# A change to a kernel

A Trainium2 kernel in Tile. Each change is traced through the code before it is run; then its result is given, and at the end why.

## The inputs

From the reference program:

~~~python
D_MODEL = 2048
BATCH = 1
SEQ = 256
DEPTH = 1
CHUNK = 64
HEAD_DIM = 128
N_HEADS_SB = 8
N_HEADS_CA = 8
W_SB = N_HEADS_SB * HEAD_DIM
W_CA = N_HEADS_CA * HEAD_DIM
LEFT_CHUNKS = 8
BAND = (LEFT_CHUNKS + 1) * CHUNK
REL_CLIP = 128
N_REL = REL_CLIP + CHUNK
Q_BLOCK = 128
D_FF = -(-8 * D_MODEL // (3 * 256)) * 256
D_PLE = 256
EPS = 1e-6
NEG = -1e30
IN_COLS = 3 * W_SB + 3 * W_CA + 2 * D_MODEL
kernel_name = "hybrid_stickbreak_chunkrel_block"
_drawn_inputs = setup_inputs
def setup_inputs(seed: int = 0) -> dict:
    key = jax.random.key(seed)
    ks = jax.random.split(key, 16)
    f32 = jnp.float32
    def w(k, shape, fan_in):
        return jax.random.normal(k, shape, f32) * fan_in ** -0.5
    def gain(k, shape):
        return 1.0 + 0.05 * jax.random.normal(k, shape, f32)
    return {
        "x": jax.random.normal(ks[0], (BATCH, SEQ, D_MODEL), f32),
        "p": jax.random.normal(ks[1], (DEPTH, BATCH, SEQ, D_PLE), f32),
        "w_in": w(ks[2], (DEPTH, D_MODEL, IN_COLS), D_MODEL),
        "w_sb_out": w(ks[3], (DEPTH, W_SB, D_MODEL), W_SB),
        "w_ca_out": w(ks[4], (DEPTH, W_CA, D_MODEL), W_CA),
        "w_mix_out": w(ks[5], (DEPTH, D_MODEL, D_MODEL), D_MODEL),
        "rel_bias": 0.3 * jax.random.normal(ks[6], (DEPTH, N_HEADS_CA, N_REL), f32),
        "g_mix": gain(ks[7], (DEPTH, D_MODEL)),
        "g_ffn": gain(ks[8], (DEPTH, D_MODEL)),
        "g_ple": gain(ks[9], (DEPTH, D_MODEL)),
        "g_final": gain(ks[10], (D_MODEL,)),
        "w_ffn_in": w(ks[11], (DEPTH, D_MODEL, 2 * D_FF), D_MODEL),
        "w_ffn_out": w(ks[12], (DEPTH, D_FF, D_MODEL), D_FF),
        "w_ple_in": w(ks[13], (DEPTH, D_PLE, D_MODEL), D_PLE),
        "w_ple_gate": w(ks[14], (DEPTH, D_MODEL, D_MODEL), D_MODEL),
    }
def setup_inputs(seed=0):
    import zlib
    import numpy as np
    out = dict(_drawn_inputs(seed))
    spreads = {}
    factors = {'g_ple': 7.021}
    for name, (base, spread) in spreads.items():
        noise = np.random.default_rng([zlib.crc32(name.encode()), seed]).standard_normal(out[name].shape)
        drawn = base * np.exp(spread * noise) if base else spread * noise
        out[name] = __import__('jax').numpy.asarray(drawn.astype(out[name].dtype))
    for name, factor in factors.items():
        out[name] = (out[name] * factor).astype(out[name].dtype)
    return out
~~~

## The kernel

This version passes the check below. Parts that the changes do not touch are left out, as marked.

~~~python
from collections import deque
from contextlib import ExitStack
import concourse.bass as bass
import concourse.tile as tile
from concourse import mybir
from concourse.masks import make_identity
from concourse._compat import with_exitstack
F32 = mybir.dt.float32
F32R = mybir.dt.float32r
AF = mybir.ActivationFunctionType
ALU = mybir.AluOpType
AX = mybir.AxisListType
PSUM = bass.MemoryType.PSUM
P = 128
S = 256
NT = 2
D = 2048
KD = D // P
HEADS = 8
W = HEADS * P
D_FF = 5632
D_PLE = 256
CHUNK = 64
REL_CLIP = 128
N_REL = REL_CLIP + CHUNK
EPS = 1e-6
NEG = -1e30
SCALE = P**-0.5
NB = 512
FB = 256
FF_BLOCKS = [12, 16, 16]
PAIRS = (2, 4, 6)
MIX_PAIRS = (4, 6)
RAW = 5
MORE = 2
X_LOADS = (3, 5, 6, 7)
@with_exitstack
def block_kernel(ctx: ExitStack, tc: tile.TileContext, x, p, w_in, w_sb_out, w_ca_out, w_mix_out,
# ... lines 39 to 45 left out
    cp = ctx.enter_context(tc.tile_pool(name="const", bufs=1))
    bp = ctx.enter_context(tc.tile_pool(name="big", bufs=1))
    wp = ctx.enter_context(tc.tile_pool(name="wts", bufs=1))
    dp = ctx.enter_context(tc.tile_pool(name="dram", bufs=1, space=bass.MemoryType.DRAM))
    ps_mm = ctx.enter_context(tc.tile_pool(name="ps_mm", bufs=4, space=PSUM))
    ps_ax = []
    def aux(name):
        pool, width, tag = ps_ax[-1]
        return pool.tile([P, width], F32, tag=tag, name=name)
    nc.scalar.preload_act_table_set("natural_log_exp_and_others")
    def const(name, shape, dt=F32):
        return cp.tile(shape, dt, tag=name, name=name)
    const("fill", [P, 40])
    T1 = bp.tile([P, KD, 2, S], F32R, tag="T1", name="T1")
    T2 = bp.tile([P, KD, 2, S], F32R, tag="T2", name="T2")
    x_ = bp.tile([P, NT, D], F32, tag="x", name="x")
    FP = bp.tile([P, 2, 2, 4, P], F32R, tag="FP", name="FP")
# ... lines 63 to 68 left out
    pin_d = dp.tile([P, NT, D], F32, tag="pin_d", name="pin_d")
    ext_d = dp.tile([P, HEADS, 384], F32, tag="ext_d", name="ext_d")
    gT = const("gT", [P, 48])
    rbc = const("rbc", [P, S])
    p2 = const("p2", [P, NT])
    r1 = {n: const(f"r1_{n}", [P, NT]) for n in ("mix", "ffn")}
    p2bc = const("p2bc", [P, S])
    rstd = {n: const(f"rstd_{n}", [P, NT]) for n in ("mix", "ffn", "ple")}
    sums = {n: const(f"sum_{n}", [P, NT, 4]) for n in ("mix", "ffn", "ple")}
    def square_sum(n, t, c, pool):
        jk = pool.tile([P, NB], F32, name="jk", **(dict(tag="af", bufs=2) if pool is late.get("pool") else dict(tag="jk", bufs=1)))
        nc.scalar.activation(jk, x_[:, t, c * NB : (c + 1) * NB], AF.Square, accum_out=sums[n][:, t, c : c + 1])
    def norm(n):
        ms = const(f"ms_{n}", [P, NT])
        nc.vector.tensor_reduce(out=ms, in_=sums[n], op=ALU.add, axis=AX.X)
        nc.vector.tensor_scalar(ms, ms, 1.0 / D, EPS, ALU.mult, ALU.add)
        return nc.gpsimd.tensor_tensor(rstd[n], ms, mhalf, ALU.pow)
    def broadcast(dst, src, pool):
        dg = pool.tile([P, S], F32, tag="dg", name="dg")
        for t in range(NT):
            nc.vector.tensor_scalar(dg[:, t * P : (t + 1) * P], ident, src[:, t : t + 1], None, ALU.mult)
        ps = aux("rps")
        nc.tensor.matmul(ps[:, :S], ones, dg, start=True, stop=True)
        nc.vector.tensor_copy(dst, ps[:, :S])
    def halve_rstd(n):
        bits = [t.bitcast(mybir.dt.int32) for t in (rstd[n], p2, r1[n])]
        nc.vector.tensor_scalar(bits[1], bits[0], 0x7F800000, None, ALU.bitwise_and)
        nc.vector.tensor_scalar(bits[2], bits[0], 0x007FFFFF, 0x3F800000, ALU.bitwise_and, ALU.bitwise_or)
    pieces = []
    tasks = deque()
    done = set()
    def run_task():
        name, fn = tasks.popleft()
        fn()
        if name is not None:
            done.add(name)
    def group(kind, wsrc, n0, kts, lhs, post, needs=lambda kt: None, row0=0, keep=None, after=None):
        ncol, nk = (NB, 2) if kind == "row" else (FB, 4)
        g = dict(kind=kind, post=post, lhs=lhs, ps=None, keep=keep, after=after)
        kts = list(kts)
        for j in range(0, len(kts), nk):
            part = kts[j : j + nk]
            r = (row0 + j) * P
            pieces.append(dict(
                g=g, kts=part, ncol=ncol, first=j == 0, last=j + nk >= len(kts),
                src=[wsrc[r : r + len(part) * P, n0 : n0 + ncol].rearrange("(k p) n -> p k n", p=P)],
                needs=[k for k in (needs(kt) for kt in part) if k is not None],
            ))
    def unit(wsrc, n0s, kts, lhs, forms, ext, slots, mid, post, needs, row0=0, pairs=PAIRS, alone=False, after=None):
        if not alone:
            state["unit"] = state.get("unit", -1) + 1
        pool = 0 if alone else state["unit"] % 2
        g = dict(kind="unit", post=post, mid=mid, slots=slots, after=after, lhs=lhs, keep=None, forms=forms, ext=ext, pool=pool,
                 side=None if alone else 1 - pool)
        kts = list(kts)
        taken = [j for j in pairs if j < len(kts) // 2 - 1]
        for i in range(len(kts) // 2):
            part = kts[2 * i : 2 * i + 2]
            r = (row0 + 2 * i) * P
            src = [wsrc[r : r + 2 * P, n0 : n0 + NB].rearrange("(k p) n -> p k n", p=P) for n0 in n0s]
            pc = dict(g=g, kts=part, ncol=NB, needs=[needs(kt) for kt in part])
            if i in taken:
                pieces.append(dict(pc, src=src, pair=True, first=i == taken[0], last=i == taken[-1]))
            else:
                for b in range(2):
                    pieces.append(dict(pc, src=[src[b]], block=b, first=i == 0, last=2 * i + 2 == len(kts)))
    def load_x(c):
        cs = slice(c * NB, (c + 1) * NB)
        dma_w.dma_start(x_[:, :, cs], xr[:, :, cs])
    def load_piece(src, ncol):
        state["ring"] += 1
        if state["more"] is not None and state["ring"] % (RAW + MORE) in (0, RAW // 2 + 1):
            raw = state["more"]()
        else:
            raw = wp.tile([P, 1024], F32, tag="raw", name="raw", bufs=RAW)
        n = src.shape[1] * ncol
        return raw[:, :n], raw[:, :n].rearrange("p (k n) -> p k n", n=ncol)
    def load(pc):
        at = state["loaded"]
# ... lines 148 to 160 left out
    def buffers(n):
        state["hl"] += 1
        i = state["hl"]
        out = []
        for tag in ("hi", "lo"):
            if i % 4 == 0 and state["fourth"] is not None:
                t = state["fourth"](tag)
            else:
                t = wp.tile([P, 1024], F32R, tag=tag, name=tag, bufs=3)
            out.append(t[:, :n])
        return out
    def minus(out, a, b):
        return nc.vector.tensor_tensor(out, a, b, ALU.subtract)
    def split(pc):
        for k in pc["needs"]:
            while k not in done:
                run_task()
        raws = pc.pop("raw")
        state["raw"] -= len(raws)
        if pc["g"]["kind"] == "unit" and len(raws) == 2:
            return split_pair(pc, *raws)
        raw, = raws
        n = raw.shape[1]
        if pc["g"]["keep"] is None:
            hi, lo = buffers(n)
        else:
            hi, lo = (t[:, pc["kts"][0] * pc["ncol"] :][:, :n] for t in pc["g"]["keep"])
        m = n // 2 if pc is pieces[0] else n
        for c in range(0, n, m):
            state["cast"] = nc.scalar.copy(hi[:, c : c + m], raw[:, c : c + m])
            pc["split"] = minus(lo[:, c : c + m], raw[:, c : c + m], hi.bitcast(F32)[:, c : c + m])
        pc["hi"] = hi.rearrange("p (k n) -> p k n", n=pc["ncol"])
        pc["lo"] = lo.rearrange("p (k n) -> p k n", n=pc["ncol"])
    def split_pair(pc, raw1, raw2):
        state["ext"] += 1
        rooms = pc["g"]["ext"]
        room = rooms[state["ext"] % len(rooms)]
        xl, xh = room[:, :1536], room[:, 1536:]
        xf = bp.tile([P, 1536], F32, tag="xf", name="xf")
# ... lines 200 to 211 left out
        minus(xl, xf, xh.bitcast(F32))
        pc["hi"], pc["lo"] = ([t[:, NB * i : NB * i + NB] for t, n in ((u, 2), (v, 2), (w, 3)) for i in range(n)]
                              for u, v, w in ((h1, h2, xh), (l1, l2, xl)))
    def three(ps, xh, xl, hi, lo, a, z):
        nc.tensor.matmul(ps, xh, hi, start=a, stop=False)
        nc.tensor.matmul(ps, xh, lo, start=False, stop=False)
        state["mm"] = nc.tensor.matmul(ps, xl, hi, start=False, stop=z)
    def row_products(ps, lhs, kt, t, hi, lo, a, z):
        three(ps, *(lhs[:, kt, c, t * P : (t + 1) * P] for c in range(2)), hi, lo, a, z)
    def pair_products(pc):
        g, (kt, kt2), lhs = pc["g"], pc["kts"], pc["g"]["lhs"]
        form = g["forms"](kt)
        hi, lo = pc["hi"], pc["lo"]
        a, z = pc["first"], pc["last"]
        if a:
            while tasks:
                run_task()
            if g["side"] is None:
                su = [aux(f"su{i}") for i in range(2)]
                g["sums"] = [t[:, o : o + 512] for t in su for o in (0, 512)]
            else:
                g["sums"] = [late["ps"][g["side"]].tile([P, 512], F32, tag="mm", name=f"su{i}") for i in range(4)]
        q1, q5, q6, q7 = g["sums"]
        c11, c21, c12, _ = g["ps"]
        def stationary(src):
            if isinstance(src, int):
                return form[:, 0, src, :], form[:, 1, src, :]
            k, t = src
            return tuple(lhs[:, k, c, t * P : (t + 1) * P] for c in range(2))
        for ps, x, w, own in ((q1, (kt, 0), 0, True), (c11, (kt2, 0), 1, False), (c12, 3, 3, False), (q5, 0, 2, True),
                              (q6, 1, 4, True), (q7, 2, 5, True), (c21, (kt2, 1), 6, False)):
            three(ps, *stationary(x), hi[w], lo[w], a and own, z and own)
        if z:
            g["mid"](g)
    def products(pc):
        g = pc["g"]
        if pc.get("pair"):
            pair_products(pc)
        elif g["kind"] == "unit":
            if pc["first"]:
                g["ps"] = g.get("ps", []) + [late["ps"][g["pool"]].tile([P, 512], F32, tag="mm", name=f"mm{t}") for t in range(2)]
            for i, kt in enumerate(pc["kts"]):
                a, z = pc["first"] and i == 0, pc["last"] and i == 1
                for t in range(2):
                    row_products(g["ps"][2 * pc["block"] + t], g["lhs"], kt, t, pc["hi"][:, i, :], pc["lo"][:, i, :], a, z)
            if g["after"] is not None and pc["block"] == 1:
                g["after"](pc["kts"])
            if pc["last"]:
                g["post"](g, pc["block"])
        elif pc is pieces[1]:
            with tc.issue_after(state["mm"].ins):
                group_products(pc)
        else:
            group_products(pc)
        del pc["hi"], pc["lo"]
    def group_products(pc):
        g = pc["g"]
        if pc["first"]:
            g["ps"] = [state["ps"].tile([P, 512], F32, tag="mm", name=f"mm{t}") for t in range(2)]
        hi, lo, lhs = pc["hi"], pc["lo"], g["lhs"]
        if pc is pieces[0]:
            for i, kt in enumerate(pc["kts"]):
                for c, w in ((0, hi), (1, hi), (0, lo)):
                    for t in range(2):
                        state["mm"] = nc.tensor.matmul(g["ps"][t], lhs[:, kt, c, t * P : (t + 1) * P], w[:, i, :],
                                                       start=i + c == 0 and w is hi, stop=i == 1 and w is lo)
        for i, kt in enumerate(pc["kts"] if pc is not pieces[0] else ()):
            a, z = pc["first"] and i == 0, pc["last"] and i == len(pc["kts"]) - 1
            for t in range(1 if g["keep"] is not None else 2):
                ps = g["ps"][t]
                if g["kind"] == "row":
                    row_products(ps, lhs, kt, t, hi[:, i, :], lo[:, i, :], a, z)
                else:
                    f = slice(t * P, (t + 1) * P)
                    nc.tensor.matmul(ps, hi[:, i, f], lhs[:, kt, :, :].rearrange("p c s -> p (c s)"),
                                     start=a, stop=False)
                    nc.tensor.matmul(ps[:, :S], lo[:, i, f], lhs[:, kt, 0, :], start=False, stop=z)
        if g["after"] is not None:
            g["after"](pc["kts"])
        if pc["last"]:
            g["post"](g["ps"])
            g["ps"] = None
    state = dict(loaded=0, split=0, at=0, raw=0, hl=0, ext=0, ps=ps_mm, fourth=None, ring=0, more=None)
    late = dict(ps=[ps_mm])
    started = {}
    def size(pc):
        return 0 if pc["g"]["keep"] is not None else len(pc["src"])
    def prefetch():
        while state["loaded"] < len(pieces) and state["raw"] + len(pieces[state["loaded"]]["src"]) <= RAW + (MORE if state["more"] is not None else 0):
            load(pieces[state["loaded"]])
            state["loaded"] += 1
        room = 2 if state["at"] < 4 + KD // 2 else 4 if state["fourth"] is not None else 3
        while state["split"] < state["loaded"] and state["split"] <= state["at"] + 3:
            pc = pieces[state["split"]]
            if state["split"] > state["at"] and sum(map(size, pieces[state["at"] : state["split"] + 1])) > room:
                break
            behind = [started["p"]]
            if pc["g"] is pieces[4]["g"]:
                behind += started.get(pc["kts"][0] - 2, [])
            with ExitStack() as order:
                for i in behind:
                    order.enter_context(tc.issue_after(i.ins))
                split(pc)
            state["split"] += 1
    def later(fn, n=3):
        for _ in range(n):
            tasks.append((None, lambda: None))
        tasks.append((None, fn))
    def flush(every=1, until=None, in_turn=False):
        while state["at"] < len(pieces) and (until is None or until not in done):
            pc = pieces[state["at"]]
            prefetch()
            products(pc)
            state["at"] += 1
            if tasks and state["at"] % every == 0:
                if in_turn:
                    with tc.issue_after(state["mm"].ins):
                        run_task()
                else:
                    run_task()
    def halves(ps, pool):
        tm = pool.tile([P, S], F32, tag="tm", name="tm", bufs=2)
        nc.scalar.copy(tm, ps[:, S:])
        sm = pool.tile([P, S], F32, tag="sm", name="sm", bufs=2)
        nc.vector.tensor_tensor(sm, ps[:, :S], tm, ALU.add)
        return sm
    def sums_of(af, f):
        (a11, a21), (a12, a22) = ([af[:, k, t * P : (t + 1) * P] for t in range(2)] for k in range(2))
        fm = state["work"]("fm").rearrange("p (f s) -> p f s", f=4)
        nc.vector.tensor_tensor(fm[:, 0, :], a21, a22, ALU.add)
        minus(fm[:, 2, :], a11, a21)
        minus(fm[:, 1, :], fm[:, 0, :], a11)
        minus(fm[:, 3, :], a12, fm[:, 1, :])
        nc.scalar.copy(f[:, 0], fm)
        minus(f[:, 1], fm, f.bitcast(F32)[:, 0])
    def into_table(dst, c, src, gain=None, key=None, forms=None, pool=None, pairs=PAIRS):
        n = ps_ax[-1][1] // S if pool is None else 2
        for k0 in range(0, 4, n):
            ps = (aux("tp") if pool is None else late["ps"][pool].tile([P, 512], F32, tag="mm", name="tp"))
            ps = ps.rearrange("p (k s) -> p k s", k=n)
            for k in range(n):
                for t in range(NT):
                    nc.tensor.transpose(ps[:, k, t * P : (t + 1) * P], src[:, t, (k0 + k) * P : (k0 + k + 1) * P], ident)
            step = n if forms is None else 2
            for k1 in range(0, n, step):
                table_part(dst, 4 * c + k0 + k1, ps[:, k1 : k1 + step, :], gain, forms, pairs)
        for k in range(4):
            done.add((key, 4 * c + k))
    def table_part(dst, kt, ps, gain, forms, pairs):
        n = ps.shape[1]
        ks = slice(kt, kt + n)
        g = None if gain is None else [gT[:, gain + kt + k : gain + kt + k + 1] for k in range(n)]
        if forms is not None and kt // 2 in pairs:
            af = state["work"]("af").rearrange("p (k s) -> p k s", k=2)
            if g is None:
                nc.scalar.copy(af, ps)
            else:
                for k in range(2):
                    nc.scalar.activation(af[:, k, :], ps[:, k, :], AF.Identity, scale=g[k])
            nc.scalar.copy(dst[:, ks, 0, :], af)
            minus(dst[:, ks, 1, :], af, dst.bitcast(F32)[:, ks, 0, :])
            sums_of(af, forms(kt))
        elif g is None:
            nc.scalar.copy(dst[:, ks, 0, :], ps)
            minus(dst[:, ks, 1, :], ps, dst.bitcast(F32)[:, ks, 0, :])
        else:
            for k in range(n):
                nc.scalar.activation(dst[:, kt + k, 0, :], ps[:, k, :], AF.Identity, scale=g[k])
                nc.vector.scalar_tensor_tensor(dst[:, kt + k, 1, :], ps[:, k, :], g[k], dst.bitcast(F32)[:, kt + k, 0, :],
                                               ALU.mult, ALU.subtract)
    mid_stack = ExitStack()
    mp = mid_stack.enter_context(tc.tile_pool(name="mid", bufs=2))
    start = ExitStack()
    ps_ax.append((start.enter_context(tc.tile_pool(name="ps_st", bufs=4, space=PSUM)), 512, "ax"))
    sp = start.enter_context(tc.tile_pool(name="start", bufs=1))
    gm = sp.tile([KD, P], F32, tag="gm", name="gm")
    pt = sp.tile([P, NT, D_PLE], F32, tag="pt", name="pt")
    dma_w.dma_start(pt, p[0, 0].rearrange("(t p) d -> p t d", p=P))
    dma_x.dma_start(gm, g_mix[0].rearrange("(k p) -> k p", p=P))
    gr = sp.tile([2 * KD, P], F32, tag="gr", name="gr")
    for j, gv in enumerate((g_ffn, g_ple)):
        dma_x.dma_start(gr[KD * j : KD * j + KD, :], gv[0].rearrange("(k p) -> k p", p=P))
    def gains(src, c0, n):
        ps = aux("gps")
        nc.tensor.transpose(ps[:, :n], src, ident[:n, :n])
        nc.vector.tensor_copy(gT[:, c0 : c0 + n], ps[:, :n])
    def x_tiles(kt, ps):
        n = ps.shape[1]
# ... lines 400 to 413 left out
    def x_pair(kt):
        x_tiles(kt, aux("xps").rearrange("p (k n) -> p k n", k=2))
        if kt % 4 == 2:
            with tc.issue_after(state["cast"].ins):
                for t in range(NT):
                    square_sum("mix", t, kt // 4, sp)
    pT = sp.tile([P, 2, 2, S], F32R, tag="pT", name="pT")
    def p_transposes():
        ps = aux("pps")[:, :512].rearrange("p (k s) -> p k s", k=2)
        for k in range(2):
            for t in range(NT):
                last = nc.tensor.transpose(ps[:, k, t * P : (t + 1) * P], pt[:, t, k * P : (k + 1) * P], ident)
        with tc.issue_after(last.ins):
            warm_up(2)
        for k in range(2):
            nc.vector.tensor_copy(pT[:, k, 0, :], ps[:, k, :])
            started["p"] = minus(pT[:, k, 1, :], ps[:, k, :], pT.bitcast(F32)[:, k, 0, :])
    def mix_norm():
        started["norm"] = norm("mix")
        broadcast(rbc, rstd["mix"], sp)
        halve_rstd("mix")
        broadcast(p2bc, p2, sp)
    warm = aux("warm")
    def warm_up(n):
        for _ in range(n):
            nc.tensor.matmul(warm[:, :P], ones, ones, start=True, stop=True)
    warm_up(6)
    p_transposes()
    tasks.append((None, lambda: gains(gm, 0, KD)))
    tasks.append((None, lambda: None))
    for kt in range(0, KD, 2):
        tasks.append((None, lambda kt=kt: x_pair(kt)))
    tasks.append((None, mix_norm))
    w2 = w_in[0]
    hneed = lambda kt: ("hmix", kt)
    def v_tile():
        return mp.tile([P, NT, NB], F32, tag="v", name="v")
    def scale_v(v, ps):
        for t in range(NT):
            nc.scalar.activation(v[:, t, :], ps[t], AF.Identity, scale=rstd["mix"][:, t : t + 1])
    v0 = v_tile()
    stores = []
    def pin_post(c):
        def post(ps):
            st = sp.tile([P, NT, NB], F32, tag="pst", name="pst", bufs=4)
            for t in range(NT):
                nc.scalar.copy(st[:, t, :], ps[t])
            stores.append(lambda: dma_w.dma_start(pin_d[:, :, c * NB : (c + 1) * NB], st))
        return post
    def v0_post(ps):
        scale_v(v0, ps)
        with tc.issue_after(state["load"].ins):
            for store in stores:
                store()
    for c in range(4):
        group("row", w_ple_in[0], c * NB, range(2), pT, pin_post(c))
    group("row", w2, 2 * W, range(KD), T1, v0_post, needs=hneed)
    flush(in_turn=True)
    gains(gr, KD, 2 * KD)
    while tasks:
        run_task()
    start.close()
    att = ExitStack()
    ps_ax.append((att.enter_context(tc.tile_pool(name="ps_at", bufs=2, space=PSUM)), 1024, "ax"))
    ap = att.enter_context(tc.tile_pool(name="att", bufs=2))
    onesr = ap.tile([P, P], F32R, tag="onesr", name="onesr", bufs=1)
    nc.gpsimd.tensor_copy(onesr, ones)
    below = ap.tile([P, P], F32R, tag="below", name="below", bufs=1)
    tri = ap.tile([P, P], F32, tag="e", name="tri", bufs=1)
# ... lines 483 to 485 left out
    past = ap.tile([P, P], F32, tag="past", name="past", bufs=1)
    nc.gpsimd.affine_select(out=past, in_=ones, compare_op=ALU.is_gt, fill=0.0, base=0,
                            pattern=[[1, P]], channel_multiplier=-1)
    def strictly_past(a):
        for v in (a[:, :512].rearrange("p (b t s) -> p b t s", b=2, t=2)[:, :, 0, :],
                  a[:, 512:].rearrange("p (b s) -> p b s", b=2)):
            nc.vector.tensor_tensor(v, v, past.unsqueeze(1).to_broadcast((P, 2, P)), ALU.mult)
    ext = ap.tile([P, HEADS, 384], F32, tag="gates", name="ext", bufs=1)
    with tc.issue_after(started["norm"].ins):
        dma_x.dma_start(ext[:, :, 127 : 127 + N_REL], rel_bias[0:1].to_broadcast((P, HEADS, N_REL)))
        for c0, n, c in ((0, 127, 127), (127 + N_REL, 384 - 127 - N_REL, 126 + N_REL)):
            nc.gpsimd.tensor_copy(ext[:, :, c0 : c0 + n], ext[:, :, c : c + 1].to_broadcast((P, HEADS, n)))
        dma_x.dma_start(ext_d, ext)
    gates = ap.tile([P, NT, 2, D], F32, tag="gates", name="gates", bufs=1)
    def feat_post(dst, h0, sc, then):
        def post(ps):
            for f in range(2):
                sm = halves(ps[f], mp)
                if sc is None:
                    nc.vector.tensor_tensor(dst[:, h0 + f, :], sm, rbc, ALU.mult)
                else:
                    nc.vector.scalar_tensor_tensor(dst[:, h0 + f, :], sm, sc, rbc, ALU.mult, ALU.mult)
            if then is not None:
                then()
        return post
    def split_y(ps, kt):
        src = ps[:, :512].rearrange("p (k s) -> p k s", k=2)
        nc.scalar.copy(T2[:, kt : kt + 2, 0, :], src)
        nc.vector.tensor_tensor(T2[:, kt : kt + 2, 1, :], src, T2.bitcast(F32)[:, kt : kt + 2, 0, :], ALU.subtract)
        done.add(("y", kt))
        done.add(("y", kt + 1))
    def split_of(*srcs):
        sh = ap.tile([P, 6 * P], F32R, tag="sh", name="sh", bufs=1)
        sl = ap.tile([P, 6 * P], F32R, tag="sl", name="sl", bufs=1)
        c = 0
        for src in srcs:
            shape = list(src.shape[1:])
            n = shape[0] * shape[1] if len(shape) == 2 else shape[0]
            hi, lo = (t[:, c : c + n] for t in (sh, sl))
            hf = hi.bitcast(F32)
            if len(shape) == 2:
                hi, lo, hf = (t.rearrange("p (a b) -> p a b", a=shape[0]) for t in (hi, lo, hf))
            nc.scalar.copy(hi, src)
            nc.vector.tensor_tensor(lo, src, hf, ALU.subtract)
            c += n
        return sh, sl
    def three_products(ps, sh, sl, ws, xs, stop):
        nc.tensor.matmul(ps, sh[:, ws], sh[:, xs], start=True, stop=False)
        nc.tensor.matmul(ps, sh[:, ws], sl[:, xs], start=False, stop=False)
        nc.tensor.matmul(ps, sl[:, ws], sh[:, xs], start=False, stop=stop)
    def weighted_values(v, h, kt, a0, a1):
        sh, sl = split_of(v[:, 0, h * P : (h + 2) * P], a0)
        yp = aux("yp")
        for j in range(2):
            o = j * S
            three_products(yp[:, o : o + S], sh, sl, slice(j * P, (j + 1) * P), slice((j + 1) * S, (j + 2) * S), False)
            nc.tensor.matmul(yp[:, o + P : o + S], v[:, 1, (h + j) * P : (h + j + 1) * P], a1(j), start=False, stop=True)
        split_y(yp, kt)
    def sb_tasks(qT, kT, v, h0):
        st = {}
        N = 6 * P
        def s1(h):
            sh, sl = split_of(kT[:, h : h + 2, :P], qT[:, h : h + 2, :])
            zt = aux("zp")
            for j in range(2):
                three_products(zt[:, j * S : (j + 1) * S], sh, sl, slice(j * P, (j + 1) * P),
                               slice((j + 1) * S, (j + 2) * S), True)
                nc.tensor.matmul(zt[:, 512 + j * P : 512 + (j + 1) * P], kT[:, h + j, P:], qT[:, h + j, P:],
                                 start=True, stop=True)
            z = zt[:, :N]
            e = ap.tile([P, N], F32, tag="e", name="e", bufs=1)
            nc.scalar.activation(e, z, AF.Abs)
            nc.scalar.activation(e, e, AF.Exp, scale=-1.0)
            nc.scalar.activation(e, e, AF.Ln, bias=1.0)
            ls = ap.tile([P, N], F32, tag="ls", name="ls", bufs=1)
# ... lines 561 to 578 left out
        def s3(h):
            a = st.pop(h)
            weighted_values(v, h, h0 + h, a[:, :512], lambda j: a[:, 512 + j * P : 512 + (j + 1) * P])
        return s1, s2, s3
    def ca_tasks(qT, kT, v, h0):
        st = {}
        parts = ((1, slice(0, 256)), (0, slice(256, 384)))
        def s1(h):
            bias = ap.tile([P, 2, 256], F32, tag="bias", name="bias")
# ... lines 588 to 600 left out
            zs = ap.tile([P, 2, 384], F32, tag="ls", name="zs", bufs=1)
            mx = ap.tile([P, 2, 2], F32, tag="mx", name="mx")
            sm = ap.tile([P, 2, 2], F32, tag="sums", name="sums")
# ... lines 604 to 615 left out
        def s2(h):
            zs = st[h]
            tp = aux("wt")
            for j in range(2):
                for b, o in ((2, j * S), (0, j * S + P), (1, 512 + j * P)):
                    nc.tensor.transpose(tp[:, o : o + P], zs[:, j, b * P : (b + 1) * P], ident)
            a = ap.tile([P, 6 * P], F32, tag="e", name="a", bufs=1)
            nc.vector.tensor_copy(a, tp[:, : 6 * P])
            st[h] = a
        def s3(h):
            a = st.pop(h)
            weighted_values(v, h, HEADS + h0 + h, a[:, :512], lambda j: a[:, 512 + j * P : 512 + (j + 1) * P])
        return s1, s2, s3
    def push_attention(s1, s2, s3):
        for s, h in ((s1, 0), (s2, 0), (s3, 0), (s1, 2), (s2, 2), (s3, 2)):
            tasks.append((None, lambda s=s, h=h: s(h)))
    def scale_table(T, kts):
        ks = slice(kts[0], kts[-1] + 1)
        by = p2bc.unsqueeze(1).to_broadcast((P, len(kts), S))
        for c in range(2):
            v = T[:, ks, c, :]
            nc.vector.tensor_tensor(v, v.bitcast(F32), by, ALU.mult)
    for mixer, make in ((0, sb_tasks), (1, ca_tasks)):
        for b in range(2):
            c0 = mixer * 3 * W + b * NB
            qT = mp.tile([P, 4, S], F32, tag="qT", name="qT")
            kT = mp.tile([P, 4, S], F32, tag="kT", name="kT")
            first = mixer == 0 and b == 0
            v = v0 if first else v_tile()
            end = mixer == 1 and b == 1
            if not first and not end:
                group("row", w2, c0 + 2 * W, range(KD), T1, lambda ps, v=v: scale_v(v, ps), needs=hneed)
            for dst, off, sc in ((qT, 0, SCALE), (kT, W, None)):
                for j in range(2):
                    then = None
                    if off and j == 1:
                        then = lambda t=make(qT, kT, v, 4 * b): push_attention(*t)
                    group("feat", w2, c0 + off + j * FB, range(KD), T1, feat_post(dst, 2 * j, sc, then), needs=hneed)
            if end:
                group("row", w2, c0 + 2 * W, range(KD), T1, lambda ps, v=v: scale_v(v, ps), needs=hneed,
                      after=lambda kts: scale_table(T1, kts))
            flush(4)
    def gate_post(m, c):
        def post(ps):
            for t in range(NT):
                nc.scalar.copy(gates[:, t, m, c * NB : (c + 1) * NB], ps[t])
        return post
    room = bp.tile([P, 4096], F32R, tag="x", name="room")
    extra = {t: mp.tile([P, 1024], F32R, tag=u, name=t) for t, u in (("hi", "qT"), ("lo", "kT"))}
    work = mp.tile([P, 1024], F32, tag="v", name="work")
    state["fourth"] = extra.get
    state["work"] = lambda name: work[:, :512] if name == "af" else work[:, 512:]
    F_gate = [FP[:, 0], FP[:, 1], room[:, 3072:].rearrange("p (c f s) -> p c f s", c=2, f=4)]
    def pair_sums(T, kt, f):
        af = state["work"]("af").rearrange("p (k s) -> p k s", k=2)
        hi, lo = (T.bitcast(F32)[:, kt : kt + 2, c, :] for c in range(2))
        nc.vector.tensor_tensor(af, hi, lo, ALU.add)
        sums_of(af, f)
    def gate_slots(c):
        return [gates[:, t, m, c * NB : (c + 1) * NB] for m in range(2) for t in range(NT)]
    def mid(g):
        q1, q5, q6, q7 = g["sums"]
        C = g["C"] = g["slots"]()
        nc.scalar.copy(C[0], q1)
        for i, q, j in ((2, q6, 0), (1, q7, 2), (3, q5, 1), (2, q5, 2)):
            nc.vector.tensor_tensor(C[i], q, C[j], ALU.add)
    def add_sums(g, b):
        for i in (2 * b, 2 * b + 1):
            nc.vector.tensor_tensor(g["C"][i], g["ps"][i], g["C"][i], ALU.add)
    for m in range(2):
        group("row", w2, 6 * W + m * D, range(KD), T1, gate_post(m, 0), needs=hneed)
    flush(3)
    for i, pair in enumerate(PAIRS):
        pair_sums(T1, 2 * pair, F_gate[i])
    for c in range(1, 4):
        unit(w2, [6 * W + m * D + c * NB for m in range(2)], range(KD), T1, lambda kt: F_gate[kt // 4 - 1],
             [room[:, :3072]], lambda c=c: gate_slots(c), mid, add_sums, hneed, alone=True)
    flush(4)
    state["fourth"] = None
    x_ = bp.tile([P, NT, D], F32, tag="x", name="x")
    for c in range(4):
        dma_x.dma_start(x_[:, :, c * NB : (c + 1) * NB], xr[:, :, c * NB : (c + 1) * NB])
    def out_post(m, c):
        def post(ps):
            cs = slice(c * NB, (c + 1) * NB)
            gt = gates[:, :, m, cs]
            for t in range(NT):
                nc.scalar.activation(gt[:, t, :], gt[:, t, :], AF.Sigmoid, scale=r1["mix"][:, t : t + 1])
            for t in range(NT):
                nc.vector.tensor_tensor(gates[:, t, m, cs], ps[t], gates[:, t, m, cs], ALU.mult)
            if m == 1:
                mg = gates[:, :, 0, cs]
                nc.vector.tensor_tensor(mg, mg, gt, ALU.add)
                later(lambda: into_table(T1, c, mg, key="mg", forms=lambda kt: FP[:, kt // 4 - 2], pairs=MIX_PAIRS))
        return post
    for c in range(4):
        for m, wo in ((0, w_sb_out), (1, w_ca_out)):
            group("row", wo[0], c * NB, range(8 * m, 8 * m + 8), T2, out_post(m, c),
                  needs=lambda kt: ("y", kt))
    flush()
    def residual_done(c, key):
        def sums_and_norm():
            for t in range(NT):
                square_sum(key, t, c, late["pool"])
            if c == 3:
                norm(key)
                if key == "ffn":
                    halve_rstd("ffn")
        tasks.append((None, sums_and_norm))
    def C_slots():
        C = late["pool"].tile([P, 4, NB], F32, tag="C", name="C", bufs=2)
        late["C"] = C
        return [C[:, i, :] for i in range(4)]
    def add_to_residual(g, b, c):
        add_sums(g, b)
        for t in range(NT):
            xc = x_[:, t, c * NB : (c + 1) * NB]
            nc.vector.tensor_tensor(xc, xc, g["C"][2 * b + t], ALU.add)
    def next_tables(T, c, gain, key, pool):
        for cc in (c - 1, c):
            fn = lambda cc=cc: into_table(T, cc, x_[:, :, cc * NB : (cc + 1) * NB], gain, key, pool=pool)
            if cc == c:
                tasks.append((None, fn))
            else:
                later(fn)
    def mix_post(c0):
        def post(g, b):
            c = c0 + b
            add_to_residual(g, b, c)
            if b == 1:
                next_tables(late["T3"], c, 16, "ffn", g["pool"])
            residual_done(c, "ffn")
            if c == 3:
                tasks.append(("p2", lambda: broadcast(p2bc, p2, late["pool"])))
        return post
    unscaled = []
    def scale_next(kts):
        unscaled.append(kts)
        while unscaled and "p2" in done:
            kts = unscaled.pop(0)
            scale_table(late["T3"], kts)
            if kts[0] // 2 in PAIRS:
                pair_sums(late["T3"], kts[0], late["F"][0][PAIRS.index(kts[0] // 2)])
    def rooms(t):
        return [t.rearrange("p k c s -> p (k c s)")[:, o : o + 3072] for o in (0, 3072)]
# ... lines 761 to 764 left out
    flush(until=("mg", KD - 1))
    att.close()
    mid_stack.close()
    lp = ctx.enter_context(tc.tile_pool(name="late", bufs=1))
    T3 = lp.tile([P, KD, 2, S], F32R, tag="T3", name="T3")
    mix_rooms.append(T3.rearrange("p k c s -> p (k c s)")[:, 5120:])
    late.update(pool=lp, T3=T3)
    ps_ff = ctx.enter_context(tc.tile_pool(name="ps_ff", bufs=4, space=PSUM))
    ps_ax.append((ps_ff, 512, "mm"))
    late["ps"].append(ps_ff)
    state["fourth"] = lambda tag: lp.tile([P, 1024], F32R, tag=tag, name=tag)
    state["work"] = lambda name: lp.tile([P, 512], F32, tag="af", name=name, bufs=2)
    state["more"] = lambda: lp.tile([P, 1024], F32, tag="raw", name="raw", bufs=MORE)
    flat = T1.rearrange("p k c s -> p (k c s)")
    F_more = lp.tile([P, 2, 2, 4, P], F32R, tag="gf", name="F_more")
    F_out = flat[:, 6144:].rearrange("p (i c f s) -> p i c f s", i=2, c=2, f=4)
    late["F"] = [[F[:, 0], F[:, 1], F_more[:, i]] for i, F in enumerate((FP, F_out))]
    def first_post(dst, c, key):
        def post(g, b):
            if b == 0:
                g["C"] = C_slots()
            for t in range(NT):
                r, ps, C = rstd["ffn"][:, t : t + 1], g["ps"][2 * b + t], g["C"][t]
                if b == 0:
                    nc.scalar.activation(C, ps, AF.Silu, scale=r)
                else:
                    nc.vector.scalar_tensor_tensor(C, ps, r, C, ALU.mult, ALU.mult)
            if b == 1:
                hidden(dst, c, key, g)
        return post
    def hidden(dst, c, key, g):
        C = late["C"]
        later(lambda: into_table(dst, c, C[:, :2, :], key=key, pool=g["pool"],
                                 forms=lambda kt: late["F"][1][kt // 4 - 1]))
    def in_post(dst, c, key):
        def post(g, b):
            add_sums(g, b)
            for t in range(NT):
                r, C = r1["ffn"][:, t : t + 1], g["C"]
                if b == 0:
                    nc.scalar.activation(C[t], C[t], AF.Silu, scale=r)
                else:
                    nc.vector.scalar_tensor_tensor(C[t], C[2 + t], r, C[t], ALU.mult, ALU.mult)
            if b == 1:
                hidden(dst, c, key, g)
        return post
    def out_unit_post(c0, last):
        def post(g, b):
            if last and c0:
                if b == 0:
                    return
                with tc.issue_after(pieces[state["at"] + 3]["split"].ins):
                    for b in range(2):
                        add_to_residual(g, b, c0 + b)
                        residual_done(c0 + b, "ple")
                next_tables(T1, c0 + b, 32, "ple", g["pool"])
                done.add("ffn end")
                return
            add_to_residual(g, b, c0 + b)
            if last:
                if b == 1:
                    next_tables(T1, c0 + b, 32, "ple", g["pool"])
                residual_done(c0 + b, "ple")
# ... lines 828 to 830 left out
        key = f"h{blk}"
# ... lines 832 to 842 left out
    def pin_load(c):
        pi = pins[c] = ple["pi"][:, c % 2]
        dma_x.dma_start(pi, pin_d[:, :, c * NB : (c + 1) * NB])
# ... lines 846 to 848 left out
    def gated(ps, t, c0, n, q):
        cs = slice(c0, c0 + n)
        pi = pins[c0 // NB][:, t, c0 % NB : c0 % NB + n]
        xc = x_[:, t, cs]
        sg = lp.tile([P, NB], F32, tag="af", name="sgr", bufs=2)[:, :n]
        nc.scalar.activation(sg, ps, AF.Sigmoid, scale=rstd["ple"][:, t : t + 1])
        nc.vector.tensor_tensor(sg, sg, pi, ALU.mult)
        nc.vector.tensor_tensor(xc, xc, sg, ALU.add)
        jk = lp.tile([P, NB], F32, tag="af", name="jk", bufs=2)[:, :n]
        nc.vector.scalar_tensor_tensor(jk, xc, 1.0 / D, xc, ALU.mult, ALU.mult,
                                       accum_out=msq[:, t, q : q + 1])
    def with_gain(t, c0, n):
        xc = x_[:, t, c0 : c0 + n]
        nc.vector.tensor_tensor(xc, xc, ple["gf"][:, c0 : c0 + n], ALU.mult)
    def sum_rest(t, q):
        nc.vector.tensor_reduce(out=rest[:, t : t + 1], in_=msq[:, t, :q], op=ALU.add, axis=AX.X)
        nc.vector.tensor_scalar(rest[:, t : t + 1], rest[:, t : t + 1], EPS, None, ALU.add)
# ... lines 866 to 885 left out
    def ple_post(c):
        def post(ps):
            for t in range(NT):
                gated(ps[t], t, c * NB, NB, c)
                with_gain(t, c * NB, NB)
            if c < 2:
                pin_load(c + 2)
        return post
    keep = [t.rearrange("p k c s -> p (k c s)") for t in (T2, T3)]
    def last_post(ps):
# ... lines 896 to 898 left out
        hi, lo = (k.rearrange("p (k n) -> p k n", n=NB) for k in keep)
        for u in range(2):
            cs = slice(u * FB, (u + 1) * FB)
            po = ps[1] if u == 0 else state["ps"].tile([P, 512], F32, tag="mm", name="mml")
# ... lines 903 to 914 left out
    flush(until="ffn end")
    ple["pi"] = lp.tile([P, 2, NT, NB], F32, tag="C", name="pi", bufs=2)
    gf = ple["gf"] = lp.tile([P, D], F32, tag="gf", name="gf")
# ... lines 918 to 921 left out
_INS = ['x', 'p', 'w_in', 'w_sb_out', 'w_ca_out', 'w_mix_out', 'rel_bias', 'g_mix', 'g_ffn', 'g_ple',
        'g_final', 'w_ffn_in', 'w_ffn_out', 'w_ple_in', 'w_ple_gate']
def kernel(**inputs):
# ... lines 925 to 929 left out
    for name in _INS:
        a = np.ascontiguousarray(inputs[name])
        arrays[f"in_{name}"] = a
        args.append(nc.dram_tensor(f"in_{name}", a.shape, mybir.dt.from_np(a.dtype), kind="ExternalInput").ap())
    args.append(nc.dram_tensor("out_0", (1, S, D), F32, kind="ExternalOutput").ap())
# ... lines 935 to 939 left out
~~~

## The check

Each version is built for the chip and then run in the instruction-level simulator with its race detector on. The run must end, and the outputs must be finite and agree with the reference within bounds. A version can fail by a data race, a semaphore race, a deadlock, NaN or inf, wrong values, a read of memory that it has not written, or a refusal by the build. The simulator fills memory that was never written with NaN and refuses most reads of bytes that still belong to an earlier tile. Tile gives a tile its slot at its first write; tiles of one tag take their slots in the order in which the code first writes them, while other ready work may be reordered; a deadlock over slots is found when the kernel is built.

## Change 1, to the kernel above

~~~diff
--- before.py
+++ after.py
@@ -114,12 +114,13 @@
                 src=[wsrc[r : r + len(part) * P, n0 : n0 + ncol].rearrange("(k p) n -> p k n", p=P)],
                 needs=[k for k in (needs(kt) for kt in part) if k is not None],
             ))
-    def unit(wsrc, n0s, kts, lhs, forms, ext, slots, mid, post, needs, row0=0, pairs=PAIRS, alone=False, after=None):
+    def unit(wsrc, n0s, kts, lhs, forms, ext, slots, mid, post, needs, row0=0, pairs=PAIRS, alone=False, after=None,
+             hold=False):
         if not alone:
             state["unit"] = state.get("unit", -1) + 1
         pool = 0 if alone else state["unit"] % 2
         g = dict(kind="unit", post=post, mid=mid, slots=slots, after=after, lhs=lhs, keep=None, forms=forms, ext=ext, pool=pool,
-                 side=None if alone else 1 - pool)
+                 side=None if alone else 1 - pool, hold=hold)
         kts = list(kts)
         taken = [j for j in pairs if j < len(kts) // 2 - 1]
         for i in range(len(kts) // 2):
@@ -224,8 +225,9 @@
         hi, lo = pc["hi"], pc["lo"]
         a, z = pc["first"], pc["last"]
         if a:
-            while tasks:
+            while tasks and not g["hold"]:
                 run_task()
+            state["hold"] = g["hold"]
             if g["side"] is None:
                 su = [aux(f"su{i}") for i in range(2)]
                 g["sums"] = [t[:, o : o + 512] for t in su for o in (0, 512)]
@@ -243,6 +245,7 @@
             three(ps, *stationary(x), hi[w], lo[w], a and own, z and own)
         if z:
             g["mid"](g)
+            state["hold"] = False
     def products(pc):
         g = pc["g"]
         if pc.get("pair"):
@@ -291,7 +294,7 @@
         if pc["last"]:
             g["post"](g["ps"])
             g["ps"] = None
-    state = dict(loaded=0, split=0, at=0, raw=0, hl=0, ext=0, ps=ps_mm, fourth=None, ring=0, more=None)
+    state = dict(loaded=0, split=0, at=0, raw=0, hl=0, ext=0, ps=ps_mm, fourth=None, ring=0, more=None, hold=False)
     late = dict(ps=[ps_mm])
     started = {}
     def size(pc):
@@ -318,12 +321,14 @@
             tasks.append((None, lambda: None))
         tasks.append((None, fn))
     def flush(every=1, until=None, in_turn=False):
+        n = 0
         while state["at"] < len(pieces) and (until is None or until not in done):
             pc = pieces[state["at"]]
             prefetch()
             products(pc)
             state["at"] += 1
-            if tasks and state["at"] % every == 0:
+            n += 1
+            if tasks and not state["hold"] and int(n / every) > int((n - 1) / every):
                 if in_turn:
                     with tc.issue_after(state["mm"].ins):
                         run_task()
@@ -380,7 +385,7 @@
                 nc.vector.scalar_tensor_tensor(dst[:, kt + k, 1, :], ps[:, k, :], g[k], dst.bitcast(F32)[:, kt + k, 0, :],
                                                ALU.mult, ALU.subtract)
     mid_stack = ExitStack()
-    mp = mid_stack.enter_context(tc.tile_pool(name="mid", bufs=2))
+    mp = mid_stack.enter_context(tc.tile_pool(name="mid", bufs=1))
     start = ExitStack()
     ps_ax.append((start.enter_context(tc.tile_pool(name="ps_st", bufs=4, space=PSUM)), 512, "ax"))
     sp = start.enter_context(tc.tile_pool(name="start", bufs=1))
@@ -430,9 +435,9 @@
             started["p"] = minus(pT[:, k, 1, :], ps[:, k, :], pT.bitcast(F32)[:, k, 0, :])
     def mix_norm():
         started["norm"] = norm("mix")
-        broadcast(rbc, rstd["mix"], sp)
         halve_rstd("mix")
         broadcast(p2bc, p2, sp)
+        broadcast(rbc, r1["mix"], sp)
     warm = aux("warm")
     def warm_up(n):
         for _ in range(n):
@@ -446,12 +451,12 @@
     tasks.append((None, mix_norm))
     w2 = w_in[0]
     hneed = lambda kt: ("hmix", kt)
-    def v_tile():
-        return mp.tile([P, NT, NB], F32, tag="v", name="v")
-    def scale_v(v, ps):
+    def v_tile(i):
+        return mp.tile([P, NT, NB], F32, tag=f"v{i}", name="v")
+    def scale_v(v, ps, by):
         for t in range(NT):
-            nc.scalar.activation(v[:, t, :], ps[t], AF.Identity, scale=rstd["mix"][:, t : t + 1])
-    v0 = v_tile()
+            nc.scalar.activation(v[:, t, :], ps[t], AF.Identity, scale=by[:, t : t + 1])
+    values = {(0, 0): v_tile(0)}
     stores = []
     def pin_post(c):
         def post(ps):
@@ -461,7 +466,7 @@
             stores.append(lambda: dma_w.dma_start(pin_d[:, :, c * NB : (c + 1) * NB], st))
         return post
     def v0_post(ps):
-        scale_v(v0, ps)
+        scale_v(values[0, 0], ps, rstd["mix"])
         with tc.issue_after(state["load"].ins):
             for store in stores:
                 store()
@@ -534,6 +539,7 @@
         nc.tensor.matmul(ps, sh[:, ws], sl[:, xs], start=False, stop=False)
         nc.tensor.matmul(ps, sl[:, ws], sh[:, xs], start=False, stop=stop)
     def weighted_values(v, h, kt, a0, a1):
+        v = values[v]
         sh, sl = split_of(v[:, 0, h * P : (h + 2) * P], a0)
         yp = aux("yp")
         for j in range(2):
@@ -635,37 +641,20 @@
         for c in range(2):
             v = T[:, ks, c, :]
             nc.vector.tensor_tensor(v, v.bitcast(F32), by, ALU.mult)
-    for mixer, make in ((0, sb_tasks), (1, ca_tasks)):
-        for b in range(2):
-            c0 = mixer * 3 * W + b * NB
-            qT = mp.tile([P, 4, S], F32, tag="qT", name="qT")
-            kT = mp.tile([P, 4, S], F32, tag="kT", name="kT")
-            first = mixer == 0 and b == 0
-            v = v0 if first else v_tile()
-            end = mixer == 1 and b == 1
-            if not first and not end:
-                group("row", w2, c0 + 2 * W, range(KD), T1, lambda ps, v=v: scale_v(v, ps), needs=hneed)
-            for dst, off, sc in ((qT, 0, SCALE), (kT, W, None)):
-                for j in range(2):
-                    then = None
-                    if off and j == 1:
-                        then = lambda t=make(qT, kT, v, 4 * b): push_attention(*t)
-                    group("feat", w2, c0 + off + j * FB, range(KD), T1, feat_post(dst, 2 * j, sc, then), needs=hneed)
-            if end:
-                group("row", w2, c0 + 2 * W, range(KD), T1, lambda ps, v=v: scale_v(v, ps), needs=hneed,
-                      after=lambda kts: scale_table(T1, kts))
-            flush(4)
+    def queries_and_keys(mixer, b, make):
+        c0 = mixer * 3 * W + b * NB
+        qT, kT = (mp.tile([P, 4, S], F32, tag=f"{n}{b}", name=n) for n in ("qT", "kT"))
+        for dst, off, sc in ((qT, 0, SCALE), (kT, W, None)):
+            for j in range(2):
+                then = None
+                if off and j == 1:
+                    then = lambda t=make(qT, kT, (mixer, b), 4 * b): push_attention(*t)
+                group("feat", w2, c0 + off + j * FB, range(KD), T1, feat_post(dst, 2 * j, sc, then), needs=hneed)
     def gate_post(m, c):
         def post(ps):
             for t in range(NT):
                 nc.scalar.copy(gates[:, t, m, c * NB : (c + 1) * NB], ps[t])
         return post
-    room = bp.tile([P, 4096], F32R, tag="x", name="room")
-    extra = {t: mp.tile([P, 1024], F32R, tag=u, name=t) for t, u in (("hi", "qT"), ("lo", "kT"))}
-    work = mp.tile([P, 1024], F32, tag="v", name="work")
-    state["fourth"] = extra.get
-    state["work"] = lambda name: work[:, :512] if name == "af" else work[:, 512:]
-    F_gate = [FP[:, 0], FP[:, 1], room[:, 3072:].rearrange("p (c f s) -> p c f s", c=2, f=4)]
     def pair_sums(T, kt, f):
         af = state["work"]("af").rearrange("p (k s) -> p k s", k=2)
         hi, lo = (T.bitcast(F32)[:, kt : kt + 2, c, :] for c in range(2))
@@ -682,25 +671,62 @@
     def add_sums(g, b):
         for i in (2 * b, 2 * b + 1):
             nc.vector.tensor_tensor(g["C"][i], g["ps"][i], g["C"][i], ALU.add)
-    for m in range(2):
-        group("row", w2, 6 * W + m * D, range(KD), T1, gate_post(m, 0), needs=hneed)
+    def four_buffers(b):
+        more = {t: mp.tile([P, 1024], F32R, tag=f"{u}{b}", name=t) for t, u in (("hi", "qT"), ("lo", "kT"))}
+        state["fourth"] = more.get
+    def columns(mixer, b):
+        return mixer * 3 * W + 2 * W + b * NB
+    def value_slots(key):
+        v = values[key] = v_tile(key[1])
+        return [v[:, t, :] for t in range(NT)]
+    def add_values(*keys):
+        def post(g, b):
+            add_sums(g, b)
+            if b < len(keys):
+                scale_v(values[keys[b]], [values[keys[b]][:, t, :] for t in range(NT)], r1["mix"])
+        return post
+    def gate_unit(n0s, slots, post, hold):
+        unit(w2, n0s, range(KD), T1, lambda kt: F_gate[kt // 4 - 1], [room[:, :3072]], slots, mid, post, hneed,
+             alone=True, hold=hold)
+    group("row", w2, 6 * W + D, range(KD), T1, gate_post(1, 0), needs=hneed, after=lambda kts: scale_table(T1, kts))
+    flush()
+    room = bp.tile([P, 4096], F32R, tag="x", name="room")
+    F_gate = [FP[:, 0], FP[:, 1], room[:, 3072:].rearrange("p (c f s) -> p c f s", c=2, f=4)]
+    work = mp.tile([P, 1024], F32, tag="v1", name="work")
+    state["work"] = lambda name: work[:, :512] if name == "af" else work[:, 512:]
+    for i, pair in enumerate(PAIRS):
+        tasks.append((None, lambda i=i, pair=pair: pair_sums(T1, 2 * pair, F_gate[i])))
+    queries_and_keys(0, 0, sb_tasks)
+    flush(4)
+    four_buffers(1)
+    gate_unit([columns(0, 1), 6 * W], lambda: value_slots((0, 1)) + [gates[:, t, 0, :NB] for t in range(NT)],
+              add_values((0, 1)), True)
+    flush(2)
+    state["fourth"] = None
+    queries_and_keys(0, 1, sb_tasks)
     flush(3)
-    for i, pair in enumerate(PAIRS):
-        pair_sums(T1, 2 * pair, F_gate[i])
+    queries_and_keys(1, 0, ca_tasks)
+    flush(2.67)
+    four_buffers(1)
+    gate_unit([columns(1, b) for b in range(2)], lambda: value_slots((1, 0)) + value_slots((1, 1)),
+              add_values((1, 0), (1, 1)), True)
     for c in range(1, 4):
-        unit(w2, [6 * W + m * D + c * NB for m in range(2)], range(KD), T1, lambda kt: F_gate[kt // 4 - 1],
-             [room[:, :3072]], lambda c=c: gate_slots(c), mid, add_sums, hneed, alone=True)
-    flush(4)
+        gate_unit([6 * W + m * D + c * NB for m in range(2)], lambda c=c: gate_slots(c), add_sums, True)
+    flush(1000)
     state["fourth"] = None
     x_ = bp.tile([P, NT, D], F32, tag="x", name="x")
     for c in range(4):
         dma_x.dma_start(x_[:, :, c * NB : (c + 1) * NB], xr[:, :, c * NB : (c + 1) * NB])
+    queries_and_keys(1, 1, ca_tasks)
+    flush(2.67)
+    work = mp.tile([P, 1024], F32, tag="v0", name="work")
     def out_post(m, c):
         def post(ps):
             cs = slice(c * NB, (c + 1) * NB)
             gt = gates[:, :, m, cs]
             for t in range(NT):
-                nc.scalar.activation(gt[:, t, :], gt[:, t, :], AF.Sigmoid, scale=r1["mix"][:, t : t + 1])
+                by = rstd if (m, c) == (1, 0) else r1
+                nc.scalar.activation(gt[:, t, :], gt[:, t, :], AF.Sigmoid, scale=by["mix"][:, t : t + 1])
             for t in range(NT):
                 nc.vector.tensor_tensor(gates[:, t, m, cs], ps[t], gates[:, t, m, cs], ALU.mult)
             if m == 1:
@@ -708,11 +734,10 @@
                 nc.vector.tensor_tensor(mg, mg, gt, ALU.add)
                 later(lambda: into_table(T1, c, mg, key="mg", forms=lambda kt: FP[:, kt // 4 - 2], pairs=MIX_PAIRS))
         return post
-    for c in range(4):
-        for m, wo in ((0, w_sb_out), (1, w_ca_out)):
-            group("row", wo[0], c * NB, range(8 * m, 8 * m + 8), T2, out_post(m, c),
-                  needs=lambda kt: ("y", kt))
-    flush()
+    for m, wo in ((0, w_sb_out), (1, w_ca_out)):
+        for c in range(4):
+            group("row", wo[0], c * NB, range(8 * m, 8 * m + 8), T2, out_post(m, c), needs=lambda kt: ("y", kt))
+        flush(2.67 if m == 0 else 1)
     def residual_done(c, key):
         def sums_and_norm():
             for t in range(NT):
~~~

### Trace

1. The hunks in order.
- `unit` gains `hold`, stored in `g`.
- `pair_products` skips the task drain when `hold` is set, and sets `state["hold"]`, which is cleared after `mid`.
- `flush` counts its own pieces with `n`, takes a fractional `every`, and runs no task during a hold.
- Pool `mid` goes to `bufs=1`.
- `rbc` is now built from `r1["mix"]`.
- Values live in a dict, tags `v0`/`v1`. Queries and keys use tags `qT0/kT0/qT1/kT1`.
- The order of projections changes: gate (1,0) first, with `scale_table` as its `after`; then queries/keys (0,0), a unit, queries/keys (0,1), (1,0), four units, and queries/keys (1,1).
- `work` sits in tag `v1`, later in `v0`. `room` is created earlier.
- Output products are ordered by m, then c. Sigmoid scales by `rstd` for (1,0) and by `r1` otherwise.

2. Scaling. Does each result get `rstd` exactly once? `halve_rstd` puts the exponent part in `p2` and the mantissa part in `r1`. `values[0, 0]` is made from unscaled T1 and scaled by `rstd`. Gate (1,0) is made piece by piece, with `scale_table` called after each piece's matmuls, so it sees unscaled T1, and it is the one given `rstd`. Everything later reads scaled T1 and uses `r1`: `rbc`, `scale_v(..., r1["mix"])` and the other sigmoids. Both broadcasts follow `halve_rstd` in `mix_norm`. The arithmetic is consistent.

3. Space in `mid`. Before: `v`, `qT` and `kT` with two slots each. Now: six one-slot tags of the same 4 KiB. `tm` and `sm` still ask for `bufs=2`. No growth is printed.

4. First task schedule. After the start, tasks are empty. The gate group has 16/2 = 8 pieces and pushes none. Three `pair_sums` tasks are queued, then queries/keys (0,0): four "feat" groups of 16/4 = 4 pieces, 16 in all, under `flush(4)`. Tasks run at n = 4, 8, 12 (the three `pair_sums`) and at 16. The last group's post pushes s1(0), s2(0), s3(0), s1(2), s2(2), s3(2) inside `products`, before the test, so n = 16 runs s1(0). `F_gate` is thus written before any unit reads it, and `work` in `v1` has had its last access.

5. First unit, 13 pieces: i=0 is n 1–2, i=1 is 3–4, pair i=2 is 5, i=3 is 6–7, pair i=4 is 8, i=5 is 9–10, pair i=6 is 11, i=7 is 12–13. With `flush(2)`, n=2 runs s2(0) and n=4 runs s3(0). The hold covers 5 to 10. At n=11 `mid` clears it, but int(5.5) is not above int(5). n=12 runs s1(2). Left over: s2(2), s3(2).

6. Is the hold needed, and does it do its work here? `aux` has pool `ps_at` with `bufs=2` of [P, 1024], and `su0`, `su1` take both slots until `mid` has read q1, q5, q6, q7. A task calling `aux` between would be queued behind them. In this unit no task runs meanwhile, and `needs` are `hmix` keys already in `done`. `value_slots((0, 1))` takes tag `v1` after `work`, whose accessors all came earlier. This unit closes cleanly.

7. Extra `hi`/`lo` buffers in `qT1`/`kT1`: `four_buffers(1)` comes before queries/keys (0,1), and `fourth` is set to None before that group's pieces exist. The unit's accesses all precede the next `qT1` write. No cycle here.

8. Queries/keys (0,1), `flush(3)`: triggers at n = 3, 6, 9, 12, 15. n=3 runs s2(2) and n=6 runs s3(2) of (0,0), so `v0` is finished with. At n=16 six tasks of stick-breaking (0,1) are pushed, and int(16/3) = int(15/3) = 5, so none runs. Six remain.

9. Queries/keys (1,0), `flush(2.67)`, 16 pieces. n/2.67 for n = 2, 3: 0.75, 1.12, trigger at 3. For 5, 6: 1.87, 2.25, trigger at 6. For 8, 9: 2.996, 3.37, trigger at 9. For 10, 11: 3.75, 4.12, trigger at 11. For 13, 14: 4.87, 5.24, trigger at 14. For 16: 5.993, whose int is 5, so no trigger. Five tasks run: s1(0), s2(0), s3(0), s1(2), s2(2). s3(2) of (0,1) stays at the head of the queue, and six `ca_tasks` entries are pushed behind it.

10. Do `qT1`/`kT1` permit the second `four_buffers(1)`? Their last printed use is as inputs of s1(2), run at n=11. The s3 body takes only `a` and `values`. That closes.

11. When does the remaining s3(2) run? The next block queues unit 2, then units c = 1..3, all with hold True, and calls `flush(1000)`: 4 × 13 = 52 pieces. int(n/1000) stays 0, so `flush` runs no task. The drain is `while tasks and not g["hold"]`, which does nothing. The `split` path needs only `hmix` keys, already done. So s3(2) is issued after all four units, in the following `flush(2.67)`.

12. What does unit 2 write? Its slots are `value_slots((1, 0)) + value_slots((1, 1))`. The first takes tag `v0`, whose old tile `values[0, 0]` is finished. The second is `v_tile(1)`, tag `v1` with one slot, held by the tile `values[0, 1]`. The pending s3(2) calls `weighted_values((0, 1), ...)`, which does `v = values[v]` and reads `v[:, 0, ...]` and `v[:, 1, ...]` from that very tile. The key (0, 1) is not overwritten, so it is the old tile object, and its release follows that read.

13. Could the scheduler pull s3(2) forward to free `v1`? It needs `yp = aux("yp")`, tag `ax` with two slots. In code order the first writes of `ax` are unit 2's `su0` and `su1`, then those of units c = 1..3, then `yp`. Tiles of one tag are first written in that order, so `yp` waits for unit 2's `su` tiles to be released.

14. Can those be released without the new `v1` tile? `mid` does `nc.scalar.copy(C[0], q1)` into `v0`, which is free. Then `tensor_tensor(C[2], q6, C[0], ADD)` writes C[2], which is `values[1, 1]` at t=0, in tag `v1`. C[1] = q7 + C[2] and C[3] = q5 + C[1] come after it. So q6, q7 and q5 cannot be consumed until `v1` is free. `su0` holds q1 and q5, `su1` holds q6 and q7: both slots stay held.

15. The cycle is therefore: the new `v1` tile waits for s3(2)'s reads; s3(2)'s matmuls, which read `values[0, 1]`, wait for an `ax` slot for `yp`; the `ax` slots wait for `mid`'s reads of q5 to q7; those wait for the new `v1` tile. Hidden lines of `sb_tasks` do not enter, since s3 and `weighted_values` are printed in full and the pushed order of six tasks is printed.

16. Remaining places. The x reload into tag `x` follows the last `room` read in code. `out_post` reads gates after the units. The m-major order needs `y` keys, which the `needs` loop can force. The new in-place activation in `scale_v` has SBUF operands and is legal for ScalarE. None fails sooner than the slot cycle.

17. Forecast: step 9's count, 16/2.67 falling just below 6, leaves one value reader behind the held units, and steps 12 to 15 make a slot cycle that does not depend on timing. No earlier fault was found, so the build should report a deadlock.

Verdict before the run: it deadlocks (chance of passing: 5 in 100).

### Result

The version deadlocked.

~~~text
DeadlockException: Deadlock detected!
Tile bias_4410 (needed by I-4411, InstDMACopy from kernel.py::596) is waiting for a slot of tag 'bias' (without tag= or offset=, a tile's tag is its name) of pool 'att' (bufs=2); all of that tag's slots are held by bias_3857, bias_4110.
Tile x_3667 (needed by I-3668, InstDMACopy from kernel.py::719) is waiting for a slot of tag 'x' (without tag= or offset=, a tile's tag is its name) of pool 'big' (bufs=1); all of that tag's slots are held by room_683.
Tile sh_3861 (needed by I-3863, InstTensorCopy from kernel.py::533) is waiting for a slot of tag 'sh' (without tag= or offset=, a tile's tag is its name) of pool 'att' (bufs=1); all of that tag's slots are held by sh_3762.
Tile v_2716 (needed by I-2718, InstTensorTensor from kernel.py::670) is waiting for a slot of tag 'v1' of pool 'mid' (bufs=1); all of that tag's slots are held by v_1440.
Tile hi_2805 (needed by I-2809, InstTensorCopy from kernel.py::204) is waiting for a slot of tag 'hi' (without tag= or offset=, a tile's tag is its name) of pool 'wts' (bufs=3); all of that tag's slots are held by hi_2722, hi_2726, hi_2752.
Tile mm0_2776 (needed by I-2778, InstMatmult from kernel.py::217) is waiting for a slot of tag 'mm' of pool 'ps_mm' (bufs=4); all of that tag's slots are held by mm0_2455, mm0_2477, mm1_2456, mm1_2478.
Tile raw_2833 (needed by I-2834, InstDMACopy from kernel.py::161) is waiting for a slot of tag 'raw' (without tag= or offset=, a tile's tag is its name) of pool 'wts' (bufs=5); all of that tag's slots are held by raw_2746, raw_2748, raw_2750, raw_2772, raw_2831.
If the tiles on a line above must be live at the same time, raise bufs= for their tag or give some of them another tag.
  line 960, in kernel: with tile.TileContext(nc, schedule_with_timeline_sim=True) as tc:
~~~

## Trying a fix

Steps 9 to 15 found this fault. `v_2716`, asked for by `mid`, waits for tag `v1`, held by `v_1440`, which is `values[0, 1]`; its reader s3(2) was left queued by 16/2.67 = 5.99. A repair can supply a sixth task slot before the second `four_buffers(1)`.

~~~diff
--- before.py
+++ after.py
@@ -707,5 +707,5 @@
     flush(3)
     queries_and_keys(1, 0, ca_tasks)
-    flush(2.67)
+    flush(2.66)
     four_buffers(1)
     gate_unit([columns(1, b) for b in range(2)], lambda: value_slots((1, 0)) + value_slots((1, 1)),
~~~

With 2.66 the triggers fall at n = 3, 6, 8, 11, 14 and 16, since 16/2.66 is 6.02. The sixth runs s3(2) of (0, 1), still at the head of the queue, before the held units claim `ax` and `v1`. The six tasks of (1, 0) wait harmlessly. The other two uses of 2.67 leave tasks that no held unit follows. The remaining risk is a second fault behind the deadlock, in the later reuse of `v0` or in the values. Chance of passing: 85 in 100.

The patched version passed the check.

The run confirms that emitting the last value reader at piece 16, before the held units, is enough for the check; the patched version was not run on a chip. The patch cures the fault. It also moves s3(0) of (0, 1) from piece 9 to piece 8, and with s3(2) gone from the queue the tasks behind it come to its head one place earlier. It rests on a narrow ratio: 16/2.66 is 6.02. A sixth trigger before the second `four_buffers(1)` is one repair and not the only one: running s3(2) in pieces 1 to 4 of unit 2, before its sums take the `ax` slots, would also put the reader first. That the other two uses of 2.67 are harmless agrees with the pass, and no further place to mend shows.

## Why change 1 failed

The rule that decides the case comes from the check's description: Tile keeps first writes of one tag in code order, so a late reader that needs an `ax` slot cannot pass the held units' sums. The `ax` link follows from the code and is not listed in the message.

Before the change, `pair_products` ran every queued task before it took those sums, so no reader of an old value tile was left behind a unit. `hold` removes that drain.

On a chip. The build stops while the instructions are being ordered, so no program exists and nothing reaches a chip.

The trace in hindsight. Step 9 decided it: five triggers for six tasks leave s3(2) at the head of the queue. Steps 11 to 15 closed the cycle. The result prints its `v1` link; the `ax` link of steps 13 to 15 is inferred from code order.

Step 10 spoke only of the last printed use of `qT1`/`kT1`, because the stick-breaking s2 is left out; no line of the message names those tags. The patched version passed with that reuse unchanged.

To carry over. When tasks are deferred past a held section that reuses a single-slot tag, count the queue at its start, with the fractional trigger worked out at the last piece. For every reader of the old tile that is still queued, check whether it needs a slot, such as a PSUM slot of `ax`, that the section takes first and cannot release until its write to the new tile is done. Emit such a reader before the section takes those slots, or give the new tile a slot of its own by a higher `bufs=` or another tag. A later place in the code does not by itself make a cycle, since Tile may reorder ready work.
